# A change to a kernel

A Trainium2 kernel in Tile for eight cores. Each change is traced through the code before it is run; then its result is given, and at the end why.

## The inputs

From the reference program:

~~~python
D_MODEL = 1024
BATCH = 1
SEQ = 1024
DEPTH = 2
A_HEADS = 8
A_HEAD_DIM = 64
A_WIDTH = A_HEADS * A_HEAD_DIM
IDX_HEADS = 8
IDX_DIM = 64
TOPK_MAX = 256
Q_BLOCK = 128
REL_BUCKETS = 32
REL_MAX_DIST = 128
B_HEADS = 4
B_KEY_DIM = 64
B_VAL_DIM = 128
B_KEY_WIDTH = B_HEADS * B_KEY_DIM
B_VAL_WIDTH = B_HEADS * B_VAL_DIM
GATE_RANK = 16
GATE_NORMALIZER = 16.0
GLA_CHUNK = 64
LRU_WIDTH = D_MODEL
LRU_BLOCKS = 4
LRU_BLOCK_DIM = LRU_WIDTH // LRU_BLOCKS
CONV_WIDTH = 4
LRU_C = 8.0
EPS = 1e-6
N_EVEN = (DEPTH + 1) // 2
N_ODD = DEPTH // 2
EVEN_SPLIT_SIZES = (
    A_WIDTH, A_WIDTH, A_WIDTH, A_WIDTH,
    IDX_HEADS * IDX_DIM, IDX_DIM, IDX_HEADS,
    B_KEY_WIDTH, B_KEY_WIDTH, B_VAL_WIDTH,
    B_VAL_WIDTH, GATE_RANK,
)
EVEN_IN = sum(EVEN_SPLIT_SIZES)
MIX_WIDTH_EVEN = A_WIDTH + B_VAL_WIDTH
kernel_name = "hybrid_dsa_gla_rglru_sandwich"
_drawn_inputs = setup_float32
def setup_float32(seed: int = 0) -> dict:
    key = jax.random.key(0)
    ks = jax.random.split(key, 20)
    f32 = jnp.float32
    def nrm(k, shape, scale):
        return jax.random.normal(k, shape, f32) * scale
    u = jax.random.uniform(ks[16], (N_ODD, LRU_WIDTH), f32, 0.9, 0.999)
    a0 = u ** (1.0 / LRU_C)
    return {
        'x': nrm(ks[0], (BATCH, SEQ, D_MODEL), 1.0),
        'rel_bias': nrm(ks[1], (REL_BUCKETS, A_HEADS), 0.2),
        'pre_norm': 1.0 + nrm(ks[2], (DEPTH, D_MODEL), 0.05),
        'post_norm': 1.0 + nrm(ks[3], (DEPTH, D_MODEL), 0.05),
        'even_w_in': nrm(ks[4], (N_EVEN, D_MODEL, EVEN_IN), D_MODEL ** -0.5),
        'even_gate_w2': nrm(ks[5], (N_EVEN, GATE_RANK, B_KEY_WIDTH), GATE_RANK ** -0.5),
        'even_gate_b2': nrm(ks[6], (N_EVEN, B_KEY_WIDTH), 0.1),
        'even_w_out': nrm(ks[7], (N_EVEN, MIX_WIDTH_EVEN, D_MODEL), MIX_WIDTH_EVEN ** -0.5),
        'odd_w_in': nrm(ks[8], (N_ODD, D_MODEL, 2 * LRU_WIDTH), D_MODEL ** -0.5),
        'odd_conv_w': nrm(ks[9], (N_ODD, CONV_WIDTH, LRU_WIDTH), CONV_WIDTH ** -0.5),
        'odd_conv_b': nrm(ks[10], (N_ODD, LRU_WIDTH), 0.02),
        'odd_w_a': nrm(ks[11], (N_ODD, LRU_BLOCKS, LRU_BLOCK_DIM, LRU_BLOCK_DIM), LRU_BLOCK_DIM ** -0.5),
        'odd_b_a': nrm(ks[12], (N_ODD, LRU_WIDTH), 0.02),
        'odd_w_x': nrm(ks[13], (N_ODD, LRU_BLOCKS, LRU_BLOCK_DIM, LRU_BLOCK_DIM), LRU_BLOCK_DIM ** -0.5),
        'odd_b_x': nrm(ks[14], (N_ODD, LRU_WIDTH), 0.02),
        'odd_lambda': jnp.log(a0) - jnp.log1p(-a0),
        'odd_w_out': nrm(ks[15], (N_ODD, LRU_WIDTH, D_MODEL), LRU_WIDTH ** -0.5),
    }
def setup_float32(seed=0):
    import zlib
    import numpy as np
    out = dict(_drawn_inputs(seed))
    spreads = {}
    factors = {'rel_bias': 3.087, 'odd_b_a': 22.387, 'odd_b_x': 8.0}
    for name, (base, spread) in spreads.items():
        noise = np.random.default_rng([zlib.crc32(name.encode()), seed]).standard_normal(out[name].shape)
        drawn = base * np.exp(spread * noise) if base else spread * noise
        out[name] = __import__('jax').numpy.asarray(drawn.astype(out[name].dtype))
    for name, factor in factors.items():
        out[name] = (out[name] * factor).astype(out[name].dtype)
    return out
def setup_inputs():
    return {k: jnp.asarray(v).astype(jnp.bfloat16) for k, v in setup_float32(0).items()}
~~~

## The kernel

This version passes the check below. Parts that the changes do not touch are left out, as marked.

~~~python
import contextlib
import math
import numpy as np
import ml_dtypes
import concourse.bass as bass
from concourse import mybir
dt = mybir.dt
A = mybir.AluOpType
F = mybir.ActivationFunctionType
X = mybir.AxisListType.X
BF, FP = dt.bfloat16, dt.float32
GROUPS = [list(range(8))]
# ... lines 13 to 23 left out
def _consts():
# ... lines 25 to 28 left out
    ident = np.eye(128, dtype=np.float32).astype(bf)
# ... lines 30 to 45 left out
    pm = (np.arange(8)[None, :] < np.arange(8)[:, None]).astype(np.float32)
    return cmask, ident, u, oneh.astype(bf), pm
def kernel(tc, ins, outs):
# ... lines 49 to 58 left out
    pid_pool = nc.gpsimd.partition_id()
    pid_dve = nc.vector.partition_id()
# ... lines 61 to 64 left out
    with es:
# ... lines 66 to 71 left out
        def T(shape, dtype, name, **k):
            return P.tile(shape, dtype, name=name, **k)
        def L(shape, dtype, name, **k):
            return stage[0].tile(shape, dtype, name=name, **k)
        es0 = contextlib.ExitStack()
        stage[0] = es0.enter_context(tc.sbuf_pool(name="layer0", bufs=1))
        def big(name):
            return PS.tile([128, 1024], FP, name=name, tag="big", bufs=2)
        def sm(name, shape=(128, 512), dtype=FP):
            return PS.tile(list(shape), dtype, name=name, tag="sm", bufs=4)
        def after(load, inst):
            tc.add_manual_dep(load.ins, inst.ins.name,
                              mybir.DependencyInfo(mybir.DependencyClass.Sync, mybir.DependencyReason.DATA), reason="load order")
        def behind(inst, first):
            tc.add_manual_dep(inst.ins, first.ins.name,
                              mybir.DependencyInfo(mybir.DependencyClass.NoSync, mybir.DependencyReason.DATA), reason="issue order")
        def load(dst, src):
            return nc.sync.dma_start(out=dst, in_=src)
        def wsl(lo, hi):
            return w_in[0, :, lo:hi].rearrange("(k p) f -> p k f", p=128)
        x = T([128, 1024], BF, "x")
        load(x[:], x_d[0, :, :])
        ident = T([128, 128], BF, "ident")
        load(ident[:], ident_d[:, :])
        prm = T([56, 128], BF, "prm")
        load(prm[0:16, :], ins["pre_norm"][:, :].rearrange("l (k p) -> (l k) p", p=128))
        w_ik = L([128, 8, 72], BF, "w_ik")
        load(w_ik[:], wsl(2560, 2632))
        w_lr = L([128, 8, 16], BF, "w_lr")
        load(w_lr[:], wsl(4168, 4184))
        w2 = L([17, 256], BF, "w2")
        load(w2[0:16, :], ins["even_gate_w2"][0, :, :])
        load(w2[16:17, :], ins["even_gate_b2"][0:1, :])
        load(prm[16:24, :], ins["odd_lambda"][0, :].rearrange("(k p) -> k p", p=128))
        load(prm[24:56, :], ins["odd_conv_w"][0].rearrange("j (k p) -> (j k) p", p=128))
        WQ = T([128, 8, 1024], BF, "WQ", tag="WQ")
        load(WQ[:, :, 512:1024], wsl(2048, 2560))
        usb = L([128, 258], FP, "usb")
        load(usb[:], u_d[:, :])
        pm = T([128, 8], FP, "pm")
        load(pm[:], pm_d[bass.ds(pid_sp, 1), :].partition_broadcast(128))
        relb = L([32, 8], BF, "relb")
        load(relb[:], ins["rel_bias"][:, :])
        oneh = L([32, 384], BF, "oneh")
        load(oneh[:], oneh_d[:, :])
        flip = L([128, 128], BF, "flip")
        load(flip[:], flip_d[:, :])
        cmask = L([128, 1024], BF, "cmask", tag="cm")
        load(cmask[:], cmask_d[:, bass.ds(1024 - pid_sp * 128, 1024)])
        ones1 = T([1, 128], BF, "ones1")
        nc.gpsimd.memset(ones1[:], 1.0)
        mhalf = T([128, 1], FP, "mhalf")
        nc.gpsimd.memset(mhalf[:], -0.5)
        junk = T([128, 1024], BF, "junk")
        onec = T([128, 1], FP, "onec")
        nc.gpsimd.memset(onec[:], 1.0)
        wt = T([128, 512], BF, "wt")
        nc.vector.memset(wt[:], 0.0)
        def warm(n, size=128):
# ... lines 131 to 136 stand in the diff
            r = T([128, ss.shape[1]], FP, name + "r")
            nc.gpsimd.tensor_scalar(out=v[:], in0=ss[:], scalar1=1.0 / n, scalar2=1e-6, op0=A.mult, op1=A.add)
            last_pow[0] = nc.gpsimd.tensor_tensor(out=r[:], in0=v[:], in1=mhalf[:].to_broadcast(list(ss.shape)), op=A.pow)
            return r
        def rstd2(src, name, scale=1.0):
            sa = T([128, 2], FP, name + "s")
            nc.scalar.activation(junk[:, 0:512], src[:, 0:512], F.Square, scale=scale / 32.0, accum_out=sa[:, 0:1])
            nc.vector.tensor_tensor_reduce(out=junk[:, 512:1024], in0=src[:, 512:1024], in1=src[:, 512:1024], scale=scale * scale / 1024.0, scalar=0.0,
                                           op0=A.mult, op1=A.add, accum_out=sa[:, 1:2])
            v = T([128, 1], FP, name + "v")
            rr = T([128, 1], FP, name + "r")
            nc.gpsimd.tensor_scalar(out=v[:], in0=sa[:, 0:1], scalar1=sa[:, 1:2], scalar2=1e-6, op0=A.add, op1=A.add)
            last_pow[0] = nc.gpsimd.tensor_tensor(out=rr[:], in0=v[:], in1=mhalf[:], op=A.pow)
            return rr
        def transposed(src, wcol, name):
            dst = T([128, 8, 128], BF, name, tag=name)
            for hf in range(2):
                pt = sm("pt" + name, (128, 4, 128), BF)
                for q in range(4):
                    k = hf * 4 + q
                    nc.tensor.transpose(pt[:, q, :], src[:, k * 128:(k + 1) * 128], ident[:])
                if hf == 0:
                    nc.vector.tensor_tensor(out=dst[:, 0:4, :], in0=pt[:], in1=wcol[:, 0:4].unsqueeze(2).to_broadcast([128, 4, 128]), op=A.mult)
                else:
                    for q in range(4):
                        nc.scalar.activation(dst[:, 4 + q, :], pt[:, q, :], F.Copy, scale=wcol[:, 4 + q:5 + q])
            return dst
        streams = iter(range(100))
        def allgather(dst, src):
            with tc.high_priority(), tc.collective(replica_groups=GROUPS, shared_outs=[dst], sems=1, stream=next(streams)) as cc:
                (r,) = cc.sems
                inc = cc.remote_dma_broadcast_einops(dst, src, remote_sem=r, repeat="R p f -> S p R f")
                cc.wait_inc(r, inc, acquire=[dst])
        r0 = rstd2(x, "r0")
        pow0 = last_pow[0]
        warm(5, 512)
        pprm = sm("pprm", (128, 16), BF)
        nc.tensor.transpose(pprm[:], prm[0:16, :], ident[0:16, 0:16])
        npre = T([128, 2, 8], FP, "npre")
        nc.vector.tensor_copy(npre[:].rearrange("p a b -> p (a b)"), pprm[:])
        xT = transposed(x, npre[:, 0, :], "xT")
        warm(4)
        pik = sm("pik")
        for k in range(8):
            nc.tensor.matmul(pik[:, 0:72], lhsT=xT[:, k, :], rhs=w_ik[:, k, :], start=(k == 0), stop=(k == 7))
        plr = sm("plr", (128, 16))
        for k in range(8):
            nc.tensor.matmul(plr[:], lhsT=xT[:, k, :], rhs=w_lr[:, k, :], start=(k == 0), stop=(k == 7))
        lr = T([128, 17], BF, "lr")
        nc.gpsimd.memset(lr[:, 16:17], 1.0)
        nc.scalar.activation(lr[:, 0:16], plr[:], F.Copy, scale=r0[:])
# ... lines 188 to 219 left out
        xnT = transposed(xn0, npre[:, 0, :], "hT")
# ... lines 221 to 235 left out
        nc.scalar.copy(Gsb[:], pG[:])
        cd = T([128, 32, 128], BF, "cd")
        for j in range(4):
            for g in range(2):
                i0 = j * 8 + g * 4
                cdi = nc.gpsimd.tensor_tensor(out=cd[:, i0:i0 + 4, :], in0=ident[:].unsqueeze(1).to_broadcast([128, 4, 128]),
                                        in1=prmT[:, 24 + i0:28 + i0].unsqueeze(2).to_broadcast([128, 4, 128]), op=A.mult)
        WK = T([128, 8, 1024], BF, "WK", tag="WK")
        ld_k = load(WK[:, :, 0:512], wsl(512, 1024))
        after(ld_k, dg0)
        load(WQ[:, :, 0:512], wsl(0, 512))
        Gd = DR.tile([8, 384], BF, name="Gd")
        load(Gd[:], Gsb[:])
        load(WK[:, :, 512:1024], wsl(1024, 1536))
        Tr = L([128, 8, 256], BF, "Tr")
        gap = Gd[:]
        load(Tr[:], bass.AP(tensor=gap.tensor, offset=gap.offset, ap=[[1, 128], [384, 8], [1, 256]]))
        warm(10)
        psc = big("psc")
        rls = {}
        def acc(h, hf):
            nc.tensor.matmul(psc[:, hf * 512:(hf + 1) * 512], lhsT=dg[:, h, :], rhs=rls[hf, h][:],
                             start=(h == 0), stop=(h == 7))
        amax2 = T([128, 2], FP, "amax2")
        def accs(u):
            hf, h2 = u
            acc(2 * h2, hf)
            acc(2 * h2 + 1, hf)
            if h2 == 3:
                nc.vector.tensor_reduce(out=amax2[:, hf:hf + 1], in_=psc[:, hf * 512:(hf + 1) * 512], axis=X, op=A.max, apply_absolute_value=True)
        units = [(hf, h2) for hf in range(2) for h2 in range(4)]
        for n, (hf, h2) in enumerate(units):
            for par in range(2):
                h = 2 * h2 + par
                pil = sm("pil")
                nc.tensor.matmul(pil[:], lhsT=iqT[:, par, h2, :], rhs=ikT[:, hf * 4:hf * 4 + 4, :], start=True, stop=True)
                rl = W2.tile([128, 512], BF, name="rl", tag="rl", bufs=4)
                rls[hf, h] = rl
                if par == 0:
                    nc.scalar.activation(rl[:], pil[:], F.Relu)
# ... lines 276 to 278 left out
                accs(units[n - 1])
        accs(units[-1])
        rn = T([128, 1], FP, "rn")
        nc.vector.tensor_scalar(out=rn[:], in0=amax2[:, 0:1], scalar1=amax2[:, 1:2], scalar2=1e-12, op0=A.max, op1=A.max)
        nc.vector.reciprocal(rn[:], rn[:])
        nc.vector.tensor_scalar(out=rn[:], in0=rn[:], scalar1=0.49, scalar2=None, op0=A.mult)
        s32 = L([128, 1024], FP, "s32")
        sbf = L([128, 1024], BF, "sbf")
# ... lines 287 to 295 stand in the diff
        junk2 = L([128, 1024], BF, "junk2", tag="ikT")
        for i in range(N_BISECT):
            dl = 2.0 ** -(i + 2)
            tlo = T([128, 1], FP, f"tlo{i}")
            thi = T([128, 1], FP, f"thi{i}")
            tl_ = nc.gpsimd.tensor_scalar(out=tlo[:], in0=thr[:], scalar1=-dl, scalar2=None, op0=A.add)
            if i == 0:
                behind(tl_, pow0)
            nc.gpsimd.tensor_scalar(out=thi[:], in0=thr[:], scalar1=dl, scalar2=None, op0=A.add)
            nc.vector.tensor_scalar(out=junk2[:], in0=sbf[:], scalar1=thr[:], scalar2=0.5 - TOPK, op0=A.is_ge, op1=A.add, accum_out=gcnt[:])
# ... lines 306 to 311 left out
        nc.vector.tensor_scalar(out=hi[:], in0=thr[:], scalar1=hw, scalar2=None, op0=A.add)
        nc.gpsimd.tensor_scalar(out=lo[:], in0=thr[:], scalar1=-hw, scalar2=None, op0=A.add)
        nc.vector.tensor_scalar(out=junk2[:], in0=sbf[:], scalar1=hi[:], scalar2=0.0, op0=A.is_ge, op1=A.add, accum_out=cnt[:])
        cand = L([128, 1024], FP, "cand")
        nc.vector.scalar_tensor_tensor(out=cand[:], in0=junk2[:], scalar=NEG, in1=s32[:], op0=A.mult, op1=A.add)
# ... lines 317 to 319 left out
        nc.gpsimd.tensor_scalar(out=kk[:], in0=cnt[:], scalar1=-1.0, scalar2=TOPK, op0=A.mult, op1=A.add)
# ... lines 321 to 323 left out
        nc.gpsimd.tensor_scalar(out=eqk[:], in0=iot[:], scalar1=kk[:], scalar2=None, op0=A.is_equal)
        m8 = T([128, 8], FP, "m8")
        nc.vector.max(m8[:], cand[:])
        t32 = T([128, 1], FP, "t32")
        nc.vector.tensor_tensor(out=m8[:], in0=m8[:], in1=eqk[:], op=A.mult)
        nc.vector.tensor_reduce(out=t32[:], in_=m8[:], axis=X, op=A.add)
        nc.vector.tensor_scalar(out=t32[:], in0=t32[:], scalar1=g8[:], scalar2=lo[:], op0=A.add, op1=A.max)
        sel = L([128, 1024], BF, "sel", tag="cm")
# ... lines 332 to 348 stand in the diff
        eq = L([128, 256], FP, "eq")
        ek = L([128, 256], FP, "ek")
        et = L([128, 256], FP, "et")
        nc.scalar.activation(et[:], pGc[:, 1, :], F.Exp)
        nc.scalar.activation(eq[:], pGc[:, 0, :], F.Exp)
        nc.scalar.activation(ek[:], pGc[:, 0, :], F.Exp, scale=-1.0)
        pgt = sm("pgt", (128, 2, 2))
        for p2 in range(2):
            nc.tensor.matmul(pgt[:, p2, :], lhsT=sp[:, p2 * 128:(p2 + 1) * 128], rhs=usb[:, 256:258], start=True, stop=True)
        U_own = L([128, 130], FP, "U_own")
        nc.scalar.copy(U_own[:, 128:130], pgt[:, :, 0])
        gmid = T([128, 2], FP, "gmid")
        nc.scalar.copy(gmid[:], pgt[:, :, 1])
        pq = sm("pq", (128, 4, 128))
        def q_chunk(c):
            for k in range(8):
                nc.tensor.matmul(pq[:, c, :], lhsT=WQ[:, k, c * 128:(c + 1) * 128], rhs=xnT[:, k, :], start=(k == 0), stop=(k == 7))
# ... lines 366 to 370 left out
        ev_qT = nc.scalar.copy(qT[:], pq[:])
        Tb = L([128, 2, 8, 128], BF, "Tb")
        def band_block(g):
            pT_ = sm("pT_", (128, 2, 2, 128))
            nc.tensor.matmul(pT_[:], lhsT=flip[:], rhs=Tr[:, 2 * g:2 * g + 2, :], start=True, stop=True)
            for dlt in range(2):
                nc.scalar.activation(Tb[:, 1 - dlt, g::4, :], pT_[:, :, dlt, :], F.Exp)
        for g in range(4):
            band_block(g)
        pv = sm("pv", (128, 8, 64))
        for k in range(8):
            nc.tensor.matmul(pv[:], lhsT=xnT[:, k, :], rhs=WK[:, k, 512:1024], start=(k == 0), stop=(k == 7))
        nc.scalar.copy(v1v[:, :, 0:64], pv[:])
        VG = L([128, 8, 520], BF, "VG")
        allgather(VG[:], v_own[:])
        w_b = L([128, 8, 1024], BF, "w_b", tag="WB")
        load(w_b[:, :, 0:512], wsl(2632, 3144))
        ld_bv = load(w_b[:, :, 512:1024], wsl(3144, 3656))
        after(ld_bv, ev_qT)
        E = L([128, 9, 8, 128], BF, "E")
        behind(nc.gpsimd.memset(E[:, 0], 0.0), pow0)
        def e_block(j):
            pl = big("pl")
            for h2 in range(4):
                for par in range(2):
                    b0 = par * 64
                    nc.tensor.matmul(pl[:, par * 512 + h2 * 128:par * 512 + (h2 + 1) * 128], lhsT=KG[b0:b0 + 64, j, h2 * 128:(h2 + 1) * 128],
# ... lines 398 to 406 stand in the diff
            nc.tensor.matmul(pqk[:], lhsT=xnT[:, k, :], rhs=w_b[:, k, 0:512], start=(k == 0), stop=(k == 7))
        qk = L([128, 512], FP, "qk", tag="qk")
        nc.scalar.copy(qk[:], pqk[:])
        kt = L([128, 256], BF, "kt")
        nc.gpsimd.tensor_tensor(out=kt[:], in0=qk[:, 256:512], in1=et[:], op=A.mult)
        e_block(2)
        e_block(3)
        pbv = sm("pbv")
        for k in range(8):
            nc.tensor.matmul(pbv[:], lhsT=xnT[:, k, :], rhs=w_b[:, k, 512:1024], start=(k == 0), stop=(k == 7))
        bv = L([128, 512], BF, "bv")
        nc.scalar.copy(bv[:], pbv[:])
        qd = L([128, 256], BF, "qd")
        kd = L([128, 256], BF, "kd")
        nc.gpsimd.tensor_tensor(out=qd[:], in0=qk[:, 0:256], in1=eq[:], op=A.mult)
        nc.gpsimd.tensor_tensor(out=kd[:], in0=qk[:, 256:512], in1=ek[:], op=A.mult)
        e_block(4)
        e_block(5)
        pU = sm("pU", (128, 2, 128))
        for h in range(4):
            r0_ = (h % 2) * 64
            nc.tensor.matmul(pU[r0_:r0_ + 64, h // 2, :], lhsT=kt[:, h * 64:(h + 1) * 64], rhs=bv[:, h * 128:(h + 1) * 128],
                             start=True, stop=True)
        nc.scalar.copy(U_own[:, 0:128].bitcast(BF), pU[:].rearrange("p a b -> p (a b)"))
        UG = L([128, 8, 130], FP, "UG")
# ... lines 432 to 442 stand in the diff
        load(w_o[:, 0:4], wo_src[:, 0:4])
        np0 = T([128, 1024], BF, "npost0")
        load(np0[:], ins["post_norm"][0:1, :].partition_broadcast(128))
        w_xr = T([128, 8, 1024], BF, "w_xr", tag="WQ")
# ... lines 447 to 452 stand in the diff
            nc.tensor.transpose(pqd[:, 2 + c, :], kd[:, c * 128:(c + 1) * 128], ident[:])
        qkT = L([128, 4, 128], BF, "qkT")
        nc.scalar.copy(qkT[:], pqd[:])
        AT0 = L([128, 4, 128], BF, "AT0")
        for par in range(2):
            pA = sm("pA", (128, 2, 128))
            b0 = par * 64
            for g in range(2):
                nc.tensor.matmul(pA[:, g, :], lhsT=qkT[b0:b0 + 64, 2 + g, :], rhs=qkT[b0:b0 + 64, g, :], start=True, stop=True)
# ... lines 462 to 483 stand in the diff
        for p2 in range(2):
            nc.vector.tensor_tensor_scan(out=cum[:, p2, :], data0=onec[:].to_broadcast([128, 8]), data1=gm[:, p2, :], initial=0.0, op0=A.mult, op1=A.add)
        tot = T([128, 2], FP, "tot")
# ... lines 487 to 557 stand in the diff
        for i, n in enumerate(["odd_conv_b", "odd_b_a", "odd_b_x"]):
            load(brow[0:1, i, :], ins[n][0:1, :])
        w_ax = L([128, 2, 8, 256], BF, "w_ax")
        load(w_ax[:, 0], ins["odd_w_a"][0].rearrange("n (k p) e -> p (n k) e", p=128))
        load(w_ax[:, 1], ins["odd_w_x"][0].rearrange("n (k p) e -> p (n k) e", p=128))
        w_oo = L([128, 8, 1024], BF, "w_oo")
# ... lines 564 to 606 stand in the diff
            for q in range(4):
                i = hf * 4 + q
                for j in range(4):
                    nc.tensor.matmul(pc[:, q, :], lhsT=cd[:, j * 8 + i, :], rhs=XR[:, i, j:j + 128], start=(j == 0), stop=False)
                nc.tensor.matmul(pc[:, q, :], lhsT=brow[0:1, 0, i * 128:(i + 1) * 128], rhs=ones1[:], start=False, stop=True)
# ... lines 612 to 623 stand in the diff
                for q in range(4):
                    i = hf * 4 + q
                    n, eh = i // 2, i % 2
                    for kk_ in range(2):
# ... lines 628 to 633 stand in the diff
            la = L([128, 4, 128], FP, "la", tag="la", bufs=2)
            nc.vector.scalar_tensor_tensor(out=la[:], in0=tr[:], scalar=1.0, in1=lam4[:, sl].unsqueeze(2).to_broadcast([128, 4, 128]), op0=A.add, op1=A.mult)
# ... lines 636 to 691 stand in the diff
            nc.sync.dma_start(out=out[0, j * 128:(j + 1) * 128, :], in_=FA[:, j, :])
~~~

## The check

Each version is built for the chip and then run in the instruction-level simulator with its race detector on. The run must end, and the outputs must be finite and agree with the reference within bounds. A version can fail by a data race, a semaphore race, a deadlock, NaN or inf, wrong values, a read of memory that it has not written, or a refusal by the build. The simulator fills memory that was never written with NaN and refuses most reads of bytes that still belong to an earlier tile. Tile gives a tile its slot at its first write; tiles of one tag take their slots in the order in which the code first writes them, while other ready work may be reordered; a deadlock over slots is found when the kernel is built. The race detector takes semaphore waits and drains, with what follows from them, as order. Queue order serves between TensorE's matmuls and transposes, except in the row-tile case below; on another engine it does not order a compute instruction's write after an earlier compute instruction's read, whatever the distance. It also counts as data races, when nothing orders them, two engines on one PSUM bank and 32-partition quadrant, reads included; two matmuls from different row tiles of one tiling mode into one bank and quadrant; and two Pool instructions in which different Q7 cores both read or both write the same 16 partitions, the cores being counted from each operand's start partition. A wait on an engine's compute instruction covers its earlier compute instructions. Most reads of SBUF or PSUM bytes last written under another tensor's name are refused, padding included.

## Change 1, to the kernel above

~~~diff
--- before.py
+++ after.py
@@ -131,6 +131,16 @@
             pw = sm("pw")
             for _ in range(n):
                 nc.tensor.matmul(pw[:, 0:size], lhsT=wt[:, 0:128], rhs=wt[:, 0:size], start=True, stop=True)
+        ident32 = T([128, 128], FP, "ident32")
+        nc.gpsimd.tensor_copy(ident32[:], ident[:])
+        ones32 = T([128, 128], FP, "ones32")
+        nc.gpsimd.memset(ones32[:], 1.0)
+        pmA = T([128, 8], FP, "pmA")
+        pmC = T([128, 8], FP, "pmC")
+        nc.gpsimd.tensor_copy(pmA[:], pm[:])
+        nc.gpsimd.memset(pmA[:, 0:1], 0.0)
+        nc.gpsimd.tensor_scalar(out=pmC[:], in0=pm[:], scalar1=-1.0, scalar2=1.0, op0=A.mult, op1=A.add)
+        nc.gpsimd.memset(pmC[:, 0:1], 0.0)
         last_pow = [None]
         def rstd_of(ss, n, name):
             v = T([128, ss.shape[1]], FP, name + "v")
@@ -287,9 +297,16 @@
         for hf in range(2):
             sl = slice(hf * 512, (hf + 1) * 512)
             nc.tensor.matmul(psc[:, sl], lhsT=ident[:], rhs=cmask[:, sl], start=False, stop=True, skip_group_check=True)
-        nc.scalar.activation(sbf[:, 0:512], psc[:, 0:512], F.Copy, scale=rn[:])
-        nc.vector.tensor_scalar(out=sbf[:, 512:1024], in0=psc[:, 512:1024], scalar1=rn[:], scalar2=None, op0=A.mult)
+        nc.scalar.activation(sbf[:], psc[:], F.Copy, scale=rn[:])
+        k_own = L([128, 512], BF, "k_own")
+        pk = sm("pk", (128, 4, 128))
+        for c in range(4):
+            for k in range(8):
+                nc.tensor.matmul(pk[:, c, :], lhsT=WK[:, k, c * 128:(c + 1) * 128], rhs=xnT[:, k, :], start=(k == 0), stop=(k == 7))
+        ev_k = nc.scalar.copy(k_own[:], pk[:].rearrange("p a b -> p (a b)"))
         nc.scalar.activation(s32[:], psc[:], F.Copy, scale=rn[:])
+        KG = L([128, 8, 512], BF, "KG")
+        allgather(KG[:], k_own[:])
         thr = T([128, 1], FP, "thr0")
         nc.vector.memset(thr[:], 0.0)
         gcnt = T([128, 1], FP, "gcnt")
@@ -332,17 +349,9 @@
         for hf in range(2):
             sl = slice(hf * 512, (hf + 1) * 512)
             nc.vector.tensor_scalar(out=sel[:, sl], in0=s32[:, sl], scalar1=t32[:], scalar2=None, op0=A.is_ge)
-        k_own = L([128, 512], BF, "k_own")
         v_own = L([128, 520], BF, "v_own")
         v1v = v_own[:].rearrange("p (h e) -> p h e", e=65)
         behind(nc.gpsimd.memset(v1v[:, :, 64:65], 1.0), pow0)
-        pk = sm("pk", (128, 4, 128))
-        for c in range(4):
-            for k in range(8):
-                nc.tensor.matmul(pk[:, c, :], lhsT=WK[:, k, c * 128:(c + 1) * 128], rhs=xnT[:, k, :], start=(k == 0), stop=(k == 7))
-        ev_k = nc.scalar.copy(k_own[:], pk[:].rearrange("p a b -> p (a b)"))
-        KG = L([128, 8, 512], BF, "KG")
-        allgather(KG[:], k_own[:])
         pGc = sm("pGc", (128, 2, 256))
         nc.tensor.matmul(pGc[:, 0, :], lhsT=usb[:, 0:128], rhs=sp[:], start=True, stop=True)
         nc.tensor.matmul(pGc[:, 1, :], lhsT=usb[:, 128:256], rhs=sp[:], start=True, stop=True)
@@ -398,9 +407,9 @@
                                      rhs=qT[b0:b0 + 64, h2, :], start=True, stop=True)
             return nc.scalar.activation(E[:, 1 + j].rearrange("p a b -> p (a b)"), pl[:], F.Exp, scale=0.125)
         ev_e0 = e_block(0)
-        w_bg = L([128, 8, 512], BF, "w_bg")
-        ld_bg = load(w_bg[:], wsl(3656, 4168))
-        after(ld_bg, ev_e0)
+        w_ag = L([128, 8, 512], BF, "w_ag")
+        ld_ag = load(w_ag[:], wsl(1536, 2048))
+        after(ld_ag, ev_e0)
         e_block(1)
         pqk = sm("pqk")
         for k in range(8):
@@ -432,11 +441,13 @@
         allgather(UG[:], U_own[:])
         ev_e6 = e_block(6)
         e_block(7)
-        band = E[:, bass.ds(pid_pool, 2)]
-        nc.gpsimd.tensor_tensor(out=band, in0=band, in1=Tb[:], op=A.mult)
-        w_ag = L([128, 8, 512], BF, "w_ag")
-        ld_ag = load(w_ag[:], wsl(1536, 2048))
-        after(ld_ag, ev_e6)
+        band = E[:, bass.ds(pid_pool, 2), 4:8, :]
+        nc.gpsimd.tensor_tensor(out=band, in0=band, in1=Tb[:, :, 4:8, :], op=A.mult)
+        band = E[:, bass.ds(pid_dve, 2), 0:4, :]
+        nc.vector.tensor_tensor(out=band, in0=band, in1=Tb[:, :, 0:4, :], op=A.mult)
+        w_bg = L([128, 8, 512], BF, "w_bg")
+        ld_bg = load(w_bg[:], wsl(3656, 4168))
+        after(ld_bg, ev_e6)
         w_o = L([128, 8, 1024], BF, "w_o", tag="WB")
         wo_src = ins["even_w_out"][0].rearrange("(k p) f -> p k f", p=128)
         load(w_o[:, 4:8], wo_src[:, 4:8])
@@ -447,6 +458,19 @@
         load(w_xr[:], ins["odd_w_in"][0, :, 0:1024].rearrange("(k p) f -> p k f", p=128))
         w_g = T([128, 8, 1024], BF, "w_g", tag="WK")
         load(w_g[:], ins["odd_w_in"][0, :, 1024:2048].rearrange("(k p) f -> p k f", p=128))
+        def gate(wt, lo_, name):
+            pg = sm("pg" + name)
+            for k in range(8):
+                nc.tensor.matmul(pg[:], lhsT=xnT[:, k, :], rhs=wt[:, k, lo_:lo_ + 512], start=(k == 0), stop=(k == 7))
+            th = L([128, 512], BF, "th" + name)
+            nc.scalar.activation(th[:], pg[:], F.Tanh, scale=0.5)
+            z = L([128, 512], FP, "z" + name)
+            nc.scalar.activation(z[:], pg[:], F.Copy, scale=0.5)
+            s = L([128, 512], FP, "sg" + name)
+            nc.gpsimd.tensor_tensor(out=s[:], in0=th[:], in1=z[:], op=A.mult)
+            nc.gpsimd.tensor_tensor(out=s[:], in0=s[:], in1=z[:], op=A.add)
+            return s
+        sag = gate(w_ag, 0, "a")
         pqd = sm("pqd", (128, 4, 128), BF)
         for c in range(2):
             nc.tensor.transpose(pqd[:, c, :], qd[:, c * 128:(c + 1) * 128], ident[:])
@@ -462,22 +486,7 @@
             nc.scalar.copy(AT0[:, par::2, :], pA[:])
         AT = L([128, 4, 128], BF, "AT")
         nc.gpsimd.affine_select(out=AT[:], in_=AT0[:], compare_op=A.is_ge, fill=0.0, base=0, pattern=[[0, 4], [1, 128]], channel_multiplier=-1)
-        def gate(wt, lo_, name):
-            pg = sm("pg" + name)
-            for k in range(8):
-                nc.tensor.matmul(pg[:], lhsT=xnT[:, k, :], rhs=wt[:, k, lo_:lo_ + 512], start=(k == 0), stop=(k == 7))
-            th = L([128, 512], BF, "th" + name)
-            nc.scalar.activation(th[:], pg[:], F.Tanh, scale=0.5)
-            z = L([128, 512], FP, "z" + name)
-            nc.scalar.activation(z[:], pg[:], F.Copy, scale=0.5)
-            s = L([128, 512], FP, "sg" + name)
-            nc.gpsimd.tensor_tensor(out=s[:], in0=th[:], in1=z[:], op=A.mult)
-            nc.gpsimd.tensor_tensor(out=s[:], in0=s[:], in1=z[:], op=A.add)
-            return s
-        sbg = gate(w_bg, 0, "b")
-        sag = gate(w_ag, 0, "a")
         mixin = L([128, 1024], BF, "mixin")
-        pselT = sm("pselT", (128, 8, 128), BF)
         gm = T([128, 2, 8], FP, "gm")
         nc.vector.tensor_tensor(out=gm[:], in0=UG[:, :, 128:130].rearrange("p j a -> p a j"), in1=pm[:].unsqueeze(1).to_broadcast([128, 2, 8]), op=A.mult)
         cum = T([128, 2, 8], FP, "cum")
@@ -487,71 +496,81 @@
         nc.vector.tensor_tensor(out=tot[:], in0=cum[:, :, 7], in1=gmid[:], op=A.add)
         selT = L([128, 8, 128], BF, "selT", tag="dg")
         for hf in range(2):
-            for c in range(hf * 4, hf * 4 + 4):
-                nc.tensor.transpose(pselT[:, c, :], sel[:, c * 128:(c + 1) * 128], ident[:])
-        nc.scalar.copy(selT[:, 0:4], pselT[:, 0:4])
-        nc.vector.tensor_copy(selT[:, 4:8], pselT[:, 4:8])
-        wS = T([128, 2, 8], FP, "wS")
+            pselT = sm("pselT", (128, 4, 128), BF)
+            for c in range(4):
+                nc.tensor.transpose(pselT[:, c, :], sel[:, (hf * 4 + c) * 128:(hf * 4 + c + 1) * 128], ident[:])
+            if hf == 0:
+                nc.scalar.copy(selT[:, 0:4], pselT[:])
+            else:
+                nc.vector.tensor_copy(selT[:, 4:8], pselT[:])
+        wE = T([128, 2, 8], FP, "wE")
         for p2 in range(2):
-            nc.scalar.activation(wS[:, p2, :], cum[:, p2, :], F.Exp, scale=-1.0, bias=tot[:, p2:p2 + 1])
+            nc.scalar.activation(wE[:, p2, :], cum[:, p2, :], F.Exp, scale=-1.0, bias=tot[:, p2:p2 + 1])
+        wS = T([128, 7, 2], BF, "wS")
+        nc.vector.tensor_tensor(out=wS[:].rearrange("p j a -> p a j"), in0=wE[:, :, 0:7], in1=pm[:, 0:7].unsqueeze(1).to_broadcast([128, 2, 7]), op=A.mult)
+        US = L([128, 7, 2, 128], BF, "US")
+        nc.vector.tensor_tensor(out=US[:], in0=UG[:, 0:7, 0:128].bitcast(BF).rearrange("p j (a v) -> p j a v", a=2),
+                                in1=wS[:].unsqueeze(3).to_broadcast([128, 7, 2, 128]), op=A.mult)
         pavs = [sm("pav0", (128, 4, 65)), sm("pav1", (128, 4, 65))]
-        for h in range(8):
-            hp = (h % 2) * 4 + h // 2
-            if h == 2:
-                nc.vector.tensor_tensor(out=wS[:], in0=wS[:], in1=pm[:].unsqueeze(1).to_broadcast([128, 2, 8]), op=A.mult)
-                WD = L([128, 7, 2, 128], BF, "WD")
-                for j in range(7):
-                    for p2 in range(2):
-                        nc.scalar.activation(WD[:, j, p2, :], ident[:], F.Copy, scale=wS[:, p2, j:j + 1])
+        rsum = T([128, 8], FP, "rsum")
+        def gated(h):
+            nc.vector.scalar_tensor_tensor(out=mixin[:, h * 64:(h + 1) * 64], in0=pavs[h % 2][:, h // 2, 0:64], scalar=rsum[:, h:h + 1],
+                                           in1=sag[:, h * 64:(h + 1) * 64], op0=A.mult, op1=A.mult)
+        def attend(h):
+            par, h2 = h % 2, h // 2
             Pt = W2.tile([128, 8, 128], BF, name="Pt", tag="Pt", bufs=3)
-            eng = nc.gpsimd if h == 7 else nc.vector
-            eng.tensor_tensor(out=Pt[:], in0=E[:, 1:9, hp, :], in1=selT[:], op=A.mult)
+            nc.vector.tensor_tensor(out=Pt[:], in0=E[:, 1:9, par * 4 + h2, :], in1=selT[:], op=A.mult)
             for c in range(8):
-                nc.tensor.matmul(pavs[h // 4][:, h % 4, :], lhsT=Pt[:, c, :], rhs=VG[:, c, h * 65:(h + 1) * 65],
+                nc.tensor.matmul(pavs[par][:, h2, :], lhsT=Pt[:, c, :], rhs=VG[:, c, h * 65:(h + 1) * 65],
                                  start=(c == 0), stop=(c == 7))
-        rsum = T([128, 8], FP, "rsum")
-        av = L([128, 8, 64], FP, "av", tag="qk")
-        for g in range(2):
-            hs = slice(g * 4, g * 4 + 4)
-            nc.vector.reciprocal(rsum[:, hs], pavs[g][:, :, 64])
-            nc.vector.tensor_tensor(out=av[:, hs], in0=pavs[g][:, :, 0:64], in1=rsum[:, hs].unsqueeze(2).to_broadcast([128, 4, 64]), op=A.mult)
-            nc.vector.tensor_tensor(out=mixin[:, g * 256:(g + 1) * 256], in0=av[:, hs].rearrange("p a b -> p (a b)"),
-                                    in1=sag[:, g * 256:(g + 1) * 256], op=A.mult)
+        for h in (0, 2, 4, 6, 1):
+            attend(h)
+        sbg = gate(w_bg, 0, "b")
+        nc.vector.reciprocal(rsum[:, 0::2], pavs[0][:, :, 64])
+        for h in (3, 5):
+            attend(h)
+        for h in (0, 2, 4, 6):
+            gated(h)
+        attend(7)
         pS = sm("pS", (128, 2, 128))
-        for p2 in range(2):
-            for j in range(7):
-                nc.tensor.matmul(pS[:, p2, :], lhsT=WD[:, j, p2, :], rhs=UG[:, j, p2 * 64:(p2 + 1) * 64].bitcast(BF), start=(j == 0), stop=(j == 6))
+        for j in range(7):
+            nc.tensor.matmul(pS[:], lhsT=ident[:], rhs=US[:, j], start=(j == 0), stop=(j == 6))
         Sb = L([128, 4, 128], BF, "Sb")
         behind(nc.gpsimd.memset(Sb[:], 0.0), pow0)
         nc.scalar.copy(Sb[0:64, 0::2, :], pS[0:64])
         nc.scalar.copy(Sb[64:128, 1::2, :], pS[64:128])
+        nc.vector.reciprocal(rsum[:, 1::2], pavs[1][:, :, 64])
+        for h in (1, 3, 5, 7):
+            gated(h)
         po = sm("po", (128, 4, 128))
         for h in range(4):
             nc.tensor.matmul(po[:, h, :], lhsT=AT[:, h, :], rhs=bv[:, h * 128:(h + 1) * 128], start=True, stop=False)
             nc.tensor.matmul(po[:, h, :], lhsT=qkT[:, h // 2, :], rhs=Sb[:, h, :], start=False, stop=True)
+        mT = T([128, 8, 128], BF, "mT", tag="xT")
         ssh = T([128, 4], FP, "ssh")
         for h in range(4):
             nc.scalar.activation(junk[:, 0:128], po[:, h, :], F.Square, scale=0.125, accum_out=ssh[:, h:h + 1])
         rh = rstd_of(ssh, 128.0, "rh")
+        pta = sm("pta", (128, 4, 128), BF)
+        for q in range(4):
+            nc.tensor.transpose(pta[:, q, :], mixin[:, q * 128:(q + 1) * 128], ident[:])
+        nc.scalar.copy(mT[:, 0:4, :], pta[:])
         rh8 = T([128, 4], FP, "rh8")
         nc.vector.tensor_scalar(out=rh8[:], in0=rh[:], scalar1=0.125, scalar2=None, op0=A.mult)
         for h in range(4):
             hs = slice(512 + h * 128, 512 + (h + 1) * 128)
             nc.vector.scalar_tensor_tensor(out=mixin[:, hs], in0=po[:, h, :], scalar=rh8[:, h:h + 1], in1=sbg[:, h * 128:(h + 1) * 128], op0=A.mult, op1=A.mult)
-        mT = T([128, 8, 128], BF, "mT", tag="xT")
         ptg = sm("ptg", (128, 4, 128), BF)
         for q in range(4):
             nc.tensor.transpose(ptg[:, q, :], mixin[:, (4 + q) * 128:(5 + q) * 128], ident[:])
         nc.scalar.copy(mT[:, 4:8, :], ptg[:])
-        pta = sm("pta", (128, 4, 128), BF)
-        for q in range(4):
-            nc.tensor.transpose(pta[:, q, :], mixin[:, q * 128:(q + 1) * 128], ident[:])
-        nc.scalar.copy(mT[:, 0:4, :], pta[:])
-        pmix = big("pmix")
-        for i, k in enumerate([4, 5, 6, 7, 0, 1, 2, 3]):
+        pm01 = [sm("pmix0"), sm("pmix1")]
+        warm(4)
+        for order, last in (((0, 1, 2, 3), False), ((4, 5, 6, 7), True)):
             for hf in range(2):
-                nc.tensor.matmul(pmix[:, hf * 512:(hf + 1) * 512], lhsT=mT[:, k, :], rhs=w_o[:, k, hf * 512:(hf + 1) * 512],
-                                 start=(i == 0), stop=(i == 7))
+                for k in order:
+                    nc.tensor.matmul(pm01[hf][:], lhsT=mT[:, k, :], rhs=w_o[:, k, hf * 512:(hf + 1) * 512],
+                                     start=(k == 0), stop=(k == 7))
         es0.close()
         stage[0] = es.enter_context(tc.sbuf_pool(name="layer1", bufs=1, reuse_waits="tile"))
         brow = L([1, 3, 1024], BF, "brow")
@@ -564,43 +583,78 @@
         load(w_oo[:], ins["odd_w_out"][0].rearrange("(k p) f -> p k f", p=128))
         np1 = L([128, 1024], BF, "npost1")
         load(np1[:], ins["post_norm"][1:2, :].partition_broadcast(128))
-        def sumsq(src, name, scale=1.0):
-            s2 = T([128, 1], FP, "ss" + name)
-            nc.scalar.activation(junk[:], src, F.Square, scale=scale, accum_out=s2[:])
-            return s2
-        rp0 = rstd_of(sumsq(pmix[:], "p0"), 1024.0, "rp0")
-        x1 = L([128, 1024], FP, "x1")
-        tmp0 = L([128, 1024], FP, "tmp0", tag="hr")
-        nc.vector.scalar_tensor_tensor(out=tmp0[:], in0=pmix[:], scalar=rp0[:], in1=np0[:], op0=A.mult, op1=A.mult)
-        nc.vector.tensor_tensor(out=x1[:], in0=tmp0[:], in1=x[:], op=A.add)
-        r1 = rstd_of(sumsq(x1[:], "1"), 1024.0, "r1")
-        xn = T([128, 1024], BF, "xn1", tag="xn")
-        nc.vector.tensor_scalar(out=xn[:], in0=x1[:], scalar1=r1[:], scalar2=None, op0=A.mult)
-        hT = transposed(xn, npre[:, 1, :], "hT1")
+        H2 = [slice(0, 512), slice(512, 1024)]
+        def sumsq2(srcs, name, scale=1.0):
+            sa = T([128, 2], FP, name + "s")
+            for i, one in enumerate(srcs):
+                nc.scalar.activation(junk[:, H2[i]], one, F.Square, scale=scale / 32.0, accum_out=sa[:, i:i + 1])
+            v = T([128, 1], FP, name + "v")
+            rr = T([128, 1], FP, name + "r")
+            nc.gpsimd.tensor_scalar(out=v[:], in0=sa[:, 0:1], scalar1=sa[:, 1:2], scalar2=1e-6, op0=A.add, op1=A.add)
+            nc.gpsimd.tensor_tensor(out=rr[:], in0=v[:], in1=mhalf[:], op=A.pow)
+            return rr
+        rp0 = sumsq2([pm01[0][:], pm01[1][:]], "rp0")
+        pn = L([128, 1024], FP, "pn", tag="pn")
+        x1b = T([128, 1024], BF, "x1b", tag="xn")
+        for hf in range(2):
+            nc.vector.tensor_tensor(out=pn[:, H2[hf]], in0=pm01[hf][:], in1=np0[:, H2[hf]], op=A.mult)
+        for hf in range(2):
+            nc.vector.scalar_tensor_tensor(out=x1b[:, H2[hf]], in0=pn[:, H2[hf]], scalar=rp0[:], in1=x[:, H2[hf]], op0=A.mult, op1=A.add)
+        r1 = sumsq2([x1b[:, H2[0]], x1b[:, H2[1]]], "r1")
+        hT = T([128, 8, 128], BF, "hT1", tag="hT1")
+        for hf in range(2):
+            pt = sm("pthT1", (128, 4, 128), BF)
+            for q in range(4):
+                k = hf * 4 + q
+                nc.tensor.transpose(pt[:, q, :], x1b[:, k * 128:(k + 1) * 128], ident[:])
+            nc.vector.tensor_tensor(out=hT[:, hf * 4:hf * 4 + 4, :], in0=pt[:],
+                                    in1=npre[:, 1, hf * 4:hf * 4 + 4].unsqueeze(2).to_broadcast([128, 4, 128]), op=A.mult)
+        R1 = T([128, 128], FP, "R1")
+        dr1 = T([128, 128], FP, "dr1")
         XR = L([128, 8, 131], BF, "XR")
-        tails = T([128, 8, 3], BF, "tails")
-        for hf in range(2):
+        pxs = []
+        def px_half(hf):
             px = sm("px", (128, 4, 128))
+            pxs.append(px)
             for q in range(4):
                 i = hf * 4 + q
                 for k in range(8):
                     nc.tensor.matmul(px[:, q, :], lhsT=w_xr[:, k, i * 128:(i + 1) * 128], rhs=hT[:, k, :], start=(k == 0), stop=(k == 7))
-            nc.vector.tensor_copy(tails[:, hf * 4:hf * 4 + 4, :], px[:, :, 125:128])
-            nc.scalar.copy(XR[:, hf * 4:hf * 4 + 4, 3:131], px[:])
+        px_half(0)
+        nc.vector.tensor_scalar(out=dr1[:], in0=ident32[:], scalar1=r1[:], scalar2=None, op0=A.mult)
+        pR = sm("pR", (128, 128))
+        nc.tensor.matmul(pR[:], lhsT=ones32[:], rhs=dr1[:], start=True, stop=True)
+        nc.scalar.copy(R1[:], pR[:])
+        px_half(1)
+        R4 = R1[:].unsqueeze(1).to_broadcast([128, 4, 128])
+        for hf in range(2):
+            nc.vector.tensor_tensor(out=XR[:, hf * 4:hf * 4 + 4, 3:131], in0=pxs[hf][:], in1=R4, op=A.mult)
+        tails = T([128, 8, 3], BF, "tails")
+        nc.vector.tensor_copy(tails[:], XR[:, :, 128:131])
         HB = T([128, 9, 24], BF, "HB")
         nc.gpsimd.memset(HB[:, 0, :], 0.0)
         allgather(HB[:, 1:9, :], tails[:].rearrange("p a b -> p (a b)"))
+        hn = T([128, 8, 128], BF, "hn", tag="xT")
+        for hf in range(2):
+            nc.vector.tensor_tensor(out=hn[:, hf * 4:hf * 4 + 4], in0=hT[:, hf * 4:hf * 4 + 4], in1=R4, op=A.mult)
         nc.vector.tensor_copy(XR[:, :, 0:3], HB[:, bass.ds(pid_dve, 1), :].rearrange("p o (a b) -> p (o a) b", b=3))
         sgT = L([128, 8, 128], FP, "sgT")
-        for hf in range(2):
+        def g_half(hf):
             pgx = sm("pgx", (128, 4, 128))
             for q in range(4):
                 i = hf * 4 + q
                 for k in range(8):
-                    nc.tensor.matmul(pgx[:, q, :], lhsT=w_g[:, k, i * 128:(i + 1) * 128], rhs=hT[:, k, :], start=(k == 0), stop=(k == 7))
+                    nc.tensor.matmul(pgx[:, q, :], lhsT=w_g[:, k, i * 128:(i + 1) * 128], rhs=hn[:, k, :], start=(k == 0), stop=(k == 7))
+            return pgx
+        def g_act(hf, pgx):
             thg = L([128, 4, 128], FP, "thg", tag="thg", bufs=2)
             nc.scalar.activation(thg[:], pgx[:], F.Tanh, scale=0.5)
+            return thg
+        def g_mul(hf, pgx, thg):
             nc.vector.scalar_tensor_tensor(out=sgT[:, hf * 4:hf * 4 + 4, :], in0=thg[:], scalar=1.0, in1=pgx[:], op0=A.add, op1=A.mult)
+        pgx0 = g_half(0)
+        thg0 = g_act(0, pgx0)
+        g_mul(0, pgx0, thg0)
         XC = L([128, 8, 128], BF, "XC")
         for hf in range(2):
             pc = sm("pc", (128, 4, 128))
@@ -612,12 +666,11 @@
             nc.scalar.copy(XC[:, hf * 4:hf * 4 + 4, :], pc[:])
         AA = L([128, 8, 128], FP, "AA")
         UU = L([128, 8, 128], FP, "UU")
-        CS = T([128, 8, 2], FP, "CS")
+        LS = T([128, 8], FP, "LS")
+        CS = T([128, 2, 8], FP, "CS")
         hraw = L([128, 8, 128], FP, "hraw", tag="hr")
-        ea = T([128, 8], FP, "ea")
-        halves = []
-        for hf in range(2):
-            sl = slice(hf * 4, hf * 4 + 4)
+        gates = []
+        for hf in range(2):
             pr = sm("pr", (128, 4, 128))
             pi = sm("pi", (128, 4, 128))
             for wi, pp in ((0, pr), (1, pi)):
@@ -628,6 +681,11 @@
                         nc.tensor.matmul(pp[:, q, :], lhsT=w_ax[:, wi, 2 * n + kk_, eh * 128:(eh + 1) * 128], rhs=XC[:, 2 * n + kk_, :],
                                          start=(kk_ == 0), stop=False)
                     nc.tensor.matmul(pp[:, q, :], lhsT=brow[0:1, 1 + wi, i * 128:(i + 1) * 128], rhs=ones1[:], start=False, stop=True)
+            gates.append((pr, pi))
+        ws, tls = [], []
+        for hf in range(2):
+            sl = slice(hf * 4, hf * 4 + 4)
+            pr, pi = gates[hf]
             tr = L([128, 4, 128], FP, "tr", tag="tr", bufs=2)
             ti = L([128, 4, 128], FP, "ti", tag="ti", bufs=2)
             nc.scalar.activation(tr[:], pr[:], F.Tanh, scale=0.5)
@@ -636,56 +694,53 @@
             nc.scalar.activation(ti[:], pi[:], F.Tanh, scale=0.5)
             nc.scalar.activation(AA[:, sl, :], la[:], F.Exp)
             tl = L([128, 4, 128], FP, "tl", tag="tl", bufs=2)
-            nc.scalar.activation(tl[:], la[:], F.Tanh, scale=-1.0)
-            a2 = L([128, 4, 128], FP, "a2", tag="a2", bufs=2)
-            nc.scalar.activation(a2[:], AA[:, sl, :], F.Square)
-            nc.vector.tensor_reduce(out=CS[:, sl, 0], in_=la[:], axis=X, op=A.add)
-            nc.scalar.activation(ea[:, sl], CS[:, sl, 0], F.Exp)
+            nc.scalar.activation(tl[:], la[:], F.Tanh, scale=-0.5)
             nc.vector.scalar_tensor_tensor(out=ti[:], in0=ti[:], scalar=1.0, in1=XC[:, sl, :], op0=A.add, op1=A.mult)
-            nc.vector.scalar_tensor_tensor(out=tl[:], in0=a2[:], scalar=1.0, in1=tl[:], op0=A.add, op1=A.mult)
-            halves.append((ti, tl))
-        for hf, (ti, tl) in enumerate(halves):
+            nc.vector.scalar_tensor_tensor(out=ti[:], in0=AA[:, sl, :], scalar=1.0, in1=ti[:], op0=A.add, op1=A.mult)
+            nc.vector.tensor_reduce(out=LS[:, sl], in_=la[:], axis=X, op=A.add)
+            ws.append(ti)
+            tls.append(tl)
+        nc.scalar.activation(CS[:, 0, :], LS[:], F.Exp)
+        for hf in range(2):
             sl = slice(hf * 4, hf * 4 + 4)
             mu = L([128, 4, 128], FP, "mu", tag="mu", bufs=2)
-            sq = nc.scalar.activation(mu[:], tl[:], F.Sqrt, scale=0.25)
-            nc.vector.tensor_tensor(out=UU[:, sl, :], in0=ti[:], in1=mu[:], op=A.mult)
-            nc.vector.tensor_tensor_scan(out=hraw[:, sl, :].rearrange("p a b -> p (a b)"), data0=AA[:, sl, :].rearrange("p a b -> p (a b)"),
-                                         data1=UU[:, sl, :].rearrange("p a b -> p (a b)"), initial=0.0, op0=A.mult, op1=A.add)
-            s0 = hf * 4
-            lk = T([128, 3], FP, f"lk{hf}")
-            nc.vector.tensor_tensor(out=lk[:], in0=ea[:, s0 + 1:s0 + 4], in1=hraw[:, s0:s0 + 3, 127], op=A.mult)
-            nc.vector.tensor_tensor(out=CS[:, s0 + 1:s0 + 4, 1], in0=hraw[:, s0 + 1:s0 + 4, 127], in1=lk[:], op=A.subtract)
-            nc.vector.tensor_copy(CS[:, s0:s0 + 1, 1], hraw[:, s0:s0 + 1, 127])
-        CG = L([128, 8, 16], FP, "CG")
+            nc.scalar.activation(mu[:], tls[hf][:], F.Sqrt, scale=0.25)
+            nc.vector.tensor_tensor(out=UU[:, sl, :], in0=ws[hf][:], in1=mu[:], op=A.mult)
+            for i in range(hf * 4, hf * 4 + 4):
+                nc.vector.tensor_tensor_scan(out=hraw[:, i, :], data0=AA[:, i, :], data1=UU[:, i, :], initial=0.0, op0=A.mult, op1=A.add)
+        nc.vector.tensor_copy(CS[:, 1, :], hraw[:, :, 127])
+        CG = T([128, 8, 16], FP, "CG")
         allgather(CG[:], CS[:].rearrange("p a b -> p (a b)"))
-        cgv = CG[:].rearrange("p j (i b) -> p i j b", b=2)
+        pgx1 = g_half(1)
+        thg1 = g_act(1, pgx1)
+        g_mul(1, pgx1, thg1)
+        x1 = L([128, 1024], FP, "x1")
+        nc.vector.scalar_tensor_tensor(out=x1[:], in0=pn[:], scalar=rp0[:], in1=x[:], op0=A.mult, op1=A.add)
+        cgv = CG[:].rearrange("p j (b i) -> p b i j", b=2)
         ca = T([128, 8, 8], FP, "ca")
         ch = T([128, 8, 8], FP, "ch")
-        pmb = pm[:].unsqueeze(1).to_broadcast([128, 8, 8])
-        nc.vector.tensor_tensor(out=ca[:], in0=cgv[:, :, :, 0], in1=pmb, op=A.mult)
-        nc.vector.tensor_tensor(out=ch[:], in0=cgv[:, :, :, 1], in1=pmb, op=A.mult)
-        nc.scalar.activation(ca[:], ca[:], F.Exp)
-        nc.vector.memset(ca[:, :, 0], 0.0)
+        nc.vector.tensor_tensor(out=ca[:], in0=cgv[:, 0], in1=pmA[:].unsqueeze(1).to_broadcast([128, 8, 8]), op=A.mult)
+        nc.vector.tensor_tensor(out=ch[:], in0=cgv[:, 1], in1=pm[:].unsqueeze(1).to_broadcast([128, 8, 8]), op=A.mult)
+        nc.vector.tensor_tensor(out=ca[:], in0=ca[:], in1=pmC[:].unsqueeze(1).to_broadcast([128, 8, 8]), op=A.add)
         hc = T([128, 8, 8], FP, "hc")
         nc.vector.tensor_tensor_scan(out=hc[:].rearrange("p a b -> p (a b)"), data0=ca[:].rearrange("p a b -> p (a b)"),
                                      data1=ch[:].rearrange("p a b -> p (a b)"), initial=0.0, op0=A.mult, op1=A.add)
         hh = L([128, 8, 128], FP, "hh", tag="hr")
         yT = L([128, 8, 128], BF, "yT")
-        pf = big("pf")
+        warm(16, 512)
+        pf = [sm("pf0"), sm("pf1")]
         for i in range(8):
             nc.vector.tensor_tensor_scan(out=hh[:, i, :], data0=AA[:, i, :], data1=UU[:, i, :], initial=hc[:, i, 7:8], op0=A.mult, op1=A.add)
-            eng = nc.gpsimd if i % 2 else nc.vector
+            eng = nc.vector if i in (3, 7) else nc.gpsimd
             eng.tensor_tensor(out=yT[:, i, :], in0=hh[:, i, :], in1=sgT[:, i, :], op=A.mult)
             for hf in range(2):
-                nc.tensor.matmul(pf[:, hf * 512:(hf + 1) * 512], lhsT=yT[:, i, :], rhs=w_oo[:, i, hf * 512:(hf + 1) * 512],
-                                 start=(i == 0), stop=(i == 7))
-        rf = rstd_of(sumsq(pf[:], "f", 0.5), 1024.0, "rpf")
-        rf2 = T([128, 1], FP, "rf2")
-        nc.vector.tensor_scalar(out=rf2[:], in0=rf[:], scalar1=0.5, scalar2=None, op0=A.mult)
-        tmpf = L([128, 1024], FP, "tmpf", tag="hr")
+                nc.tensor.matmul(pf[hf][:], lhsT=yT[:, i, :], rhs=w_oo[:, i, hf * 512:(hf + 1) * 512], start=(i == 0), stop=(i == 7))
+        rf = sumsq2([pf[0][:], pf[1][:]], "rpf", 0.5)
+        pn1 = L([128, 1024], FP, "pn1", tag="pn")
+        for hf in range(2):
+            nc.vector.scalar_tensor_tensor(out=pn1[:, H2[hf]], in0=pf[hf][:], scalar=0.5, in1=np1[:, H2[hf]], op0=A.mult, op1=A.mult)
         fin = L([128, 1024], BF, "fin")
-        nc.vector.scalar_tensor_tensor(out=tmpf[:], in0=pf[:], scalar=rf2[:], in1=np1[:], op0=A.mult, op1=A.mult)
-        nc.vector.tensor_tensor(out=fin[:], in0=tmpf[:], in1=x1[:], op=A.add)
+        nc.vector.scalar_tensor_tensor(out=fin[:], in0=pn1[:], scalar=rf[:], in1=x1[:], op0=A.mult, op1=A.add)
         FA = L([128, 8, 1024], BF, "FA")
         allgather(FA[:], fin[:])
         for j in range(8):
~~~

### Trace

1. Hunks in order:
- H1: new fp32 `ident32`, `ones32`, `pmA`, `pmC`, built on Pool.
- H2: `sbf` is evacuated by one ScalarE read of `psc`; `pk`, `k_own`, `KG` and its gather come before `s32`.
- H3: the old K block goes.
- H4, H5: `w_ag` and `w_bg` swap load positions; the band multiply splits by heads 4:8 (Pool) and 0:4 (DVE).
- H6: `gate` moves up; `sag` comes first.
- H7: attention tail: `pselT` in two tiles, `US` replaces `WD`, `pav0`/`pav1` by parity, per-head `gated`, `pm01` in tag sm.
- H8: layer 1 start: `sumsq2`, `x1b`, `R1`, `hn`, `XR` scaled late.
- H9, H10: gate matmuls grouped, tanh identity changed, per-channel scans, `CS` as [128,2,8].
- H11: carry scan with `pmA`/`pmC`, `pf` in sm, final norm.

2. H1. Do the sources exist? `load(ident[:]...)` and `load(pm[:]...)` precede, and no printed load before `pm` waits on Pool, so a Pool stall there ends. `pmA` is copied, then column 0 zeroed; both writes start at partition 0, so each Q7 core stays on its own 16 partitions. `pmC` = 1 − pm with column 0 zero. All columns are written before a read.

3. H2. Does the early `pk` find its data and a slot? `WK[:, :, 0:512]` is loaded by `ld_k` and `xnT` is formed before. Tag sm has four slots; the `pil` tiles before it are freed by their relu. Each `pk[:, c, :]` group finishes k=7 before c+1 starts, so a `start` that clears the bank's bits costs no open sum. `sbf[:]` reads two banks of `psc` in one instruction, just as `s32` does beside it. `KG` is a fresh untagged tile, and the gathers keep their code order, K before V. `ev_k` is still defined, earlier. Closed.

4. H4/H5. `w_ag` waits on `ev_e0`, `w_bg` on `ev_e6`. Is either gate ahead of its load? `gate(w_ag)` follows block 7, `gate(w_bg)` follows five attends; the dependencies point backwards. For the band, core 0 touches E rows 0:2, core 3 rows 3:5, core 7 rows 7:9 of 9. Heads 4:8 and 0:4 are disjoint bytes, `Tb` is sliced alike, and `pid_dve` is a VectorE value. Readers `E[:, 1:9, par * 4 + h2, :]` follow in code, so tracked dependencies order them. Row 0 is memset.

5. H7, sm slots. First writes run: pga, pqd, pA, pA, pselT, pselT, pav0 (h=0), pav1 (h=1), pgb, pS, po, pta, ptg, pw, pm0, pm1. Could `po` starve? At pS the four slots were last taken by pav0, pav1, pgb, pS. pav0 ends with `gated` 0,2,4,6, issued before `attend(7)`; pgb ends with `z`. Neither waits on `po`. `pm01` is named before `warm(4)`, but a slot is given at first write, so pw comes first and is released. No cycle.

6. Bank sharing. pav0 carries h=0,2,4,6 in columns of 65, each group closed at c=7 before the next; `reciprocal(rsum[:, 0::2], pavs[0][:, :, 64])` sits after h=6. While DVE reads pav0, PE writes pav1, another bank. pav1 takes 1, 3, 5, 7 and is read after 7. PE then writes pS, a different bank. Same-bank pairs of two engines inside a tile are serialised by Tile.

7. Are the head indices right? h=5: par 1, h2 2, E column 6, VG 325:390, pavs[1][:,2], `sag` 320:384, mixin 320:384. The old map gives hp = 4+2 = 6. Agreement. `rsum[:, 1::2]` puts head 5 in column 5.

8. `US`. `UG[:, 0:7, 0:128]` in fp32 is 256 bf16 per j, split a=2, v=128, the layout in which `U_own` was written from `pU`. `wS[p,j,a]` = wE[p,a,j]·pm[j], all 14 values written through the permuted view. Free dims are 7, 2, 128, three, which the Trainium skill's three 3-D pattern layout for two-tensor VectorE operations admits. pS sums j=0..6 through the identity, one start and one stop over 256 columns; j=7 always has pm 0. The product is now rounded to bf16 before the sum, a small relative error. `Sb` takes the same halves as before.

9. `pm01`: k=0..3 for half 0, then half 1, then 4..7; start at k=0, stop at k=7, separate banks. mT 0:4 comes from `pta`, 4:8 from `ptg`; all mixin columns are written first.

10. H8. `x1b` = pn·rp0 + x, with pn = pmix·np0: the old x1. Its r1 is now applied late: dr1[k,n] = δ·r1[k], ones32ᵀ·dr1 gives r1[n] on every partition, so R4[:, q, t] = r1[t], matching px's free axis t. Both operands are fp32 and the output is an fp32 128-column bank region. hn = hT·R4 for the gate matmuls. Does any consumer get unscaled data? `XR` and `tails` come after scaling; `tails` = XR columns 128:131, t = 125..127. Closed. Slots: pthT1 twice, px0, pR, px1; the two pm01 end at the `pn` multiplies. `hn` takes tag xT after mT's matmuls; `x1b` takes tag xn after earlier xn readers.

11. H9. pr0, pi0, pr1, pi1 fill all four sm slots. Before them pgx0 is read by `g_act` and `g_mul`, and pc by the XC copy, so none is held. pgx1 follows, once pr0's tanh is done. Tags la, tr, ti, tl have two buffers and two live halves.

12. Arithmetic: tanh(−la/2) = (1−a)/(1+a); its square root times (1+a) is √(1−a²). With `scale=0.25` giving a half and (tanh+1) giving two, UU matches. la is at most 0, so the root argument is non-negative. The eight `hraw` scans now start from 0 per channel, so the old `lk` correction is rightly absent. CS[:,0] is exp of the channel's log sum, CS[:,1] the final state; "(b i)" unpacks in that order.

13. Carry: at core 3, ca = 0, a1, a2, 1,1,1,1,1 and ch = h0, h1, h2, 0...; the zero at j=0 resets between channels, and column 7 holds the carry. At core 0, ca is 0,1,...,1 and ch 0, giving 0. Correct at core 7 too: a1..a6, then pm[7]=0 gives 1.

14. H11. `pn1` reuses tag pn after x1, its last reader, issued earlier. rf is formed with 0.5, pn1 carries 0.5, fin = pn1·rf + x1. `hh` reuses hr after the copy of hraw. ScalarE and DVE reads of each pf bank are ordered by Tile.

15. Space: permanent growth is about 2.6 KiB; layer 1 adds 4 KiB for pn and drops 4 KiB for a2. The total cannot be formed from the printed lines.

16. Weighing: the riskiest new access is the sm ring with both pav tiles held across pgb, and pav1 across pS; it is closed by `for h in (0, 2, 4, 6): gated(h)` before `po`. The remaining doubts are the unseen space total and bf16 rounding in `x1b` and `US`. The forecast is a pass.

Verdict before the run: it passes the check (chance of passing: 80 in 100).

### Result

The version passed the check.

## Why change 1 passed

A near version read memory that it had not written, or went out of bounds:

~~~text
concourse.bass_interp.WorkerFailure: Worker process crashed during simulation: 1 (exit code 1), 2 (exit code 1), 3 (exit code 1), 4 (exit code 1), 5 (exit code 1), 6 (exit code 1), 7 (exit code 1), 8 (exit code 1)
Worker 1 raised RuntimeError: Attempt to read data for sbuf tensor s32_462 (id: 69) accessed memory that's uninitialized
(The other workers' errors are in this exception's `raised`, and on stderr.)
~~~

From that version to this one:

~~~diff
--- before.py
+++ after.py
@@ -299,4 +299,13 @@
             nc.tensor.matmul(psc[:, sl], lhsT=ident[:], rhs=cmask[:, sl], start=False, stop=True, skip_group_check=True)
         nc.scalar.activation(sbf[:], psc[:], F.Copy, scale=rn[:])
+        k_own = L([128, 512], BF, "k_own")
+        pk = sm("pk", (128, 4, 128))
+        for c in range(4):
+            for k in range(8):
+                nc.tensor.matmul(pk[:, c, :], lhsT=WK[:, k, c * 128:(c + 1) * 128], rhs=xnT[:, k, :], start=(k == 0), stop=(k == 7))
+        ev_k = nc.scalar.copy(k_own[:], pk[:].rearrange("p a b -> p (a b)"))
+        nc.scalar.activation(s32[:], psc[:], F.Copy, scale=rn[:])
+        KG = L([128, 8, 512], BF, "KG")
+        allgather(KG[:], k_own[:])
         thr = T([128, 1], FP, "thr0")
         nc.vector.memset(thr[:], 0.0)
@@ -341,16 +350,7 @@
             sl = slice(hf * 512, (hf + 1) * 512)
             nc.vector.tensor_scalar(out=sel[:, sl], in0=s32[:, sl], scalar1=t32[:], scalar2=None, op0=A.is_ge)
-        k_own = L([128, 512], BF, "k_own")
         v_own = L([128, 520], BF, "v_own")
         v1v = v_own[:].rearrange("p (h e) -> p h e", e=65)
         behind(nc.gpsimd.memset(v1v[:, :, 64:65], 1.0), pow0)
-        pk = sm("pk", (128, 4, 128))
-        for c in range(4):
-            for k in range(8):
-                nc.tensor.matmul(pk[:, c, :], lhsT=WK[:, k, c * 128:(c + 1) * 128], rhs=xnT[:, k, :], start=(k == 0), stop=(k == 7))
-        ev_k = nc.scalar.copy(k_own[:], pk[:].rearrange("p a b -> p (a b)"))
-        nc.scalar.activation(s32[:], psc[:], F.Copy, scale=rn[:])
-        KG = L([128, 8, 512], BF, "KG")
-        allgather(KG[:], k_own[:])
         pGc = sm("pGc", (128, 2, 256))
         nc.tensor.matmul(pGc[:, 0, :], lhsT=usb[:, 0:128], rhs=sp[:], start=True, stop=True)
~~~

The easiest place to break was the score tile `s32`. Its only printed writer is `nc.scalar.activation(s32[:], psc[:], F.Copy, scale=rn[:])`. The candidate step `nc.vector.scalar_tensor_tensor(out=cand[:], in0=junk2[:], scalar=NEG, in1=s32[:], op0=A.mult, op1=A.add)` reads all 1024 columns, and the loop that fills `sel` reads them again.

In the near version that activation stood in the moved K block, after the `sel` loop. Tile takes dependencies from code order, so the earlier reads had no write to wait for, and the bytes were still unwritten. The message names `s32_462` as "uninitialized". The reader is likely the `cand` step, the first printed one; the message does not name the instruction.

This version moves the block, the `s32` write with it, ahead of the bisection. All 1024 columns are then written under that name before `cand` and `sel`. The K matmuls may precede the write because `pk` takes the sm tag while `psc` holds its own big-tag slot, and `psc` gains no later write before `s32` reads it.

The deciding rule, a read must follow a write, comes from the check and the message.

On a chip. No chip run of this version is shown, and a pass in the simulator leaves that open.

The trace in hindsight. The forecast was right, but no step asked whether `s32` is written before `cand` and `sel` read it. Step 3 mentions `s32` only in "just as `s32` does beside it", and step 1 only lists an order. The near version's fault lies exactly there.

Step 1 is also false in saying that `KG` and its gather come before `s32`: in the diff only `k_own`, `pk` and the copy `ev_k` stand before the `s32` write, and `KG` and `allgather(KG[:], k_own[:])` stand after it.

The unseen space total in step 15 is settled by the passing build; the bf16 rounding doubt in step 16 is settled for these inputs.

To carry over. When a block moves in Tile code, find for each tile it writes the first reader in code order, and check that the write still stands before it.
